# A change to a kernel

A Trainium2 kernel in Tile. Each change is traced through the code before it is run; then its result is given, and at the end why.

## The inputs

From the reference program:

~~~python
D_MODEL = 1024
BATCH = 1
SEQ = 128
DEPTH = 2
DEC_BATCH = 1
DEC_SEQ = 512
PAST_LEN = 128
GRID_W = 64
N_EVEN = (DEPTH + 1) // 2
N_ODD = DEPTH // 2
N_SUB = 3
HEAD_DIM = 64
N_RET = 8
RET_DK = 64
RET_DV = 64
RET_CHUNK = 128
RET_GN_EPS = 1e-5
N_Q = 8
N_KV = 2
Q_GROUP = N_Q // N_KV
Q_BLOCK = 128
ROPE_THETA = 10000.0
N_NA = 16
NA_KR_MAX = 8
NA_KC = 16
D_FF = 2816
EPS = 1e-6
RET_W = N_RET * RET_DK
RET_VW = N_RET * RET_DV
GQA_W = N_Q * HEAD_DIM
KV_W = N_KV * HEAD_DIM
AB_IN = 2 * RET_W + 2 * RET_VW + GQA_W + 2 * KV_W
AB_SPLITS = (RET_W, 2 * RET_W, 2 * RET_W + RET_VW, 2 * RET_W + 2 * RET_VW,
             2 * RET_W + 2 * RET_VW + GQA_W, 2 * RET_W + 2 * RET_VW + GQA_W + KV_W)
AB_OUT = RET_VW + GQA_W
NA_W = N_NA * HEAD_DIM
kernel_name = 'hybrid_flow_retention_gqa_natten'
_drawn_inputs = setup_inputs
def setup_inputs(seed: int = 0) -> dict:
    key = jax.random.key(seed)
    ks = jax.random.split(key, 26)
    def nrm(i, shape, scale):
        return jax.random.normal(ks[i], shape, jnp.float32) * scale
    D = D_MODEL
    decay_logit = jnp.log(2.0 ** (5.0 + jnp.arange(N_RET, dtype=jnp.float32)) - 1.0)
    return {
        'x_prompt': nrm(0, (BATCH, SEQ, D), 1.0),
        'x_sample': nrm(1, (DEC_BATCH, DEC_SEQ, D), 1.0),
        'cache_gqa_k': nrm(2, (DEC_BATCH, N_EVEN, PAST_LEN, N_KV, HEAD_DIM), 1.0),
        'cache_gqa_v': nrm(3, (DEC_BATCH, N_EVEN, PAST_LEN, N_KV, HEAD_DIM), 1.0),
        'state_ret_fwd': nrm(4, (DEC_BATCH, N_EVEN, N_RET, RET_DK, RET_DV), 0.5),
        'state_ret_bwd': nrm(5, (DEC_BATCH, N_EVEN, N_RET, RET_DK, RET_DV), 0.5),
        'cache_na_k': nrm(6, (DEC_BATCH, N_ODD, PAST_LEN, N_NA, HEAD_DIM), 1.0),
        'cache_na_v': nrm(7, (DEC_BATCH, N_ODD, PAST_LEN, N_NA, HEAD_DIM), 1.0),
        'c': nrm(8, (DEC_BATCH, D), 1.0),
        'c_ctx': nrm(9, (D,), 1.0),
        'mod_w': nrm(10, (DEPTH, D, 3 * N_SUB * D), 0.5 * D ** -0.5),
        'mod_b': nrm(11, (DEPTH, 3 * N_SUB * D), 0.02),
        'norm_pre': 1.0 + nrm(12, (DEPTH, N_SUB, D), 0.02),
        'norm_post': 1.0 + nrm(13, (DEPTH, N_SUB, D), 0.02),
        'ffn_w_in': nrm(14, (DEPTH, 2, D, 2 * D_FF), D ** -0.5),
        'ffn_w_out': nrm(15, (DEPTH, 2, D_FF, D), D_FF ** -0.5),
        'ab_w_in': nrm(16, (N_EVEN, D, AB_IN), D ** -0.5),
        'ab_w_out': nrm(17, (N_EVEN, AB_OUT, D), AB_OUT ** -0.5),
        'ret_decay_fwd': decay_logit[None, :] + nrm(18, (N_EVEN, N_RET), 0.1),
        'ret_decay_bwd': decay_logit[None, :] + nrm(19, (N_EVEN, N_RET), 0.1),
        'ret_gn': 1.0 + nrm(20, (N_EVEN, RET_VW), 0.02),
        'gqa_q_norm': 1.0 + nrm(21, (N_EVEN, HEAD_DIM), 0.02),
        'gqa_k_norm': 1.0 + nrm(22, (N_EVEN, HEAD_DIM), 0.02),
        'na_w_qkv': nrm(23, (N_ODD, D, 3 * NA_W), D ** -0.5),
        'na_w_out': nrm(24, (N_ODD, NA_W, D), NA_W ** -0.5),
        'na_rpb': nrm(25, (N_ODD, N_NA, 2 * NA_KR_MAX - 1, 2 * NA_KC - 1), 0.1),
    }
def setup_inputs(seed=0):
    import zlib
    import numpy as np
    out = dict(_drawn_inputs(seed))
    spreads = {}
    factors = {'cache_gqa_k': 5.477,
     'cache_gqa_v': 4.189,
     'norm_post': 5.704,
     'ret_gn': 8.0,
     'gqa_q_norm': 8.0,
     'gqa_k_norm': 3.494,
     'na_rpb': 5.276}
    for name, (base, spread) in spreads.items():
        noise = np.random.default_rng([zlib.crc32(name.encode()), seed]).standard_normal(out[name].shape)
        drawn = base * np.exp(spread * noise) if base else spread * noise
        out[name] = __import__('jax').numpy.asarray(drawn.astype(out[name].dtype))
    for name, factor in factors.items():
        out[name] = (out[name] * factor).astype(out[name].dtype)
    return out
~~~

## The kernel

This version passes the check below. Parts that the changes do not touch are left out, as marked.

~~~python
import itertools
from contextlib import ExitStack
import concourse.bass as bass
import concourse.tile as tile
from concourse import mybir
from concourse._compat import with_exitstack
F32 = mybir.dt.float32
F32R = mybir.dt.float32r
BF16 = mybir.dt.bfloat16
AF = mybir.ActivationFunctionType
ALU = mybir.AluOpType
AX = mybir.AxisListType
D = 1024
NK = D // 128
NT = 5
TOK = NT * 128
SAMPLE, PROMPT = 0, 1
D_FF = 2816
N_FF = D_FF // 128
PARTS = (2, 4, 4, 4, 4, 4)
EPS = 1e-6
W_BUFS = 5
# ... lines 23 to 28 stand in the diff
        self.nc, self.raw_pool, self.w_pool, self.specs = nc, raw_pool, w_pool, specs
        self.raws, self.ready = [], []
        self.n_dma = self.n_split = self.n_get = self.n_done = 0
        self.late, self.extra = late, {}
        self.limit = W_BUFS
    def load(self):
        if self.n_dma == len(self.specs):
            return
        k, n, srcs = self.specs[self.n_dma][1]
        raw = self.raw_pool.tile([128, 1024], F32, tag="raw", name="raw", bufs=RAW_BUFS)
        view = raw[:, :k * n].rearrange("p (k n) -> p k n", k=k)
        for p0, np_, c0, src in srcs:
            self.nc.sync.dma_start(out=view[p0:p0 + np_, :, c0:c0 + src.shape[-1]], in_=src)
        self.raws.append(raw)
        self.n_dma += 1
    def _room(self):
# ... lines 45 to 47 left out
        if key in self.late:
            return key in self.extra
        held = [k for k, _ in self.specs[self.n_done:self.n_split] if k not in self.late]
        return len(held) < self.limit
    def pump(self):
        while self.n_dma < min(len(self.specs), self.n_split + RAW_BUFS):
            self.load()
        while self._room():
            self.split()
            self.load()
    def split(self):
        key, (k, n, _) = self.specs[self.n_split]
        raw = self.raws.pop(0)
        if key in self.late:
            hi, lo = self.extra.pop(key)()
        else:
            hi = self.w_pool.tile([128, 1024], F32R, tag="whi", name="whi", bufs=W_BUFS)
            lo = self.w_pool.tile([128, 1024], F32R, tag="wlo", name="wlo", bufs=W_BUFS)
        self.nc.scalar.copy(hi[:, :k * n], raw[:, :k * n])
        self.nc.vector.tensor_tensor(
            out=lo[:, :k * n], in0=raw[:, :k * n], in1=hi[:, :k * n].bitcast(F32), op=ALU.subtract
        )
        self.ready.append(
            (hi[:, :k * n].rearrange("p (k n) -> p k n", k=k), lo[:, :k * n].rearrange("p (k n) -> p k n", k=k))
        )
        self.n_split += 1
    def get(self, key):
        assert self.specs[self.n_get][0] == key, (self.specs[self.n_get][0], key)
        self.n_get += 1
        return self.ready.pop(0)
# ... lines 78 to 80 left out
PASSES = ((0, 0), (0, 1), (1, 0))
GROUPS = ((0, 384), (384, 256))
def whole(src):
    return src.shape[1], src.shape[2], [(0, 128, 0, src)]
def kblock(w, k0, nk, c0, n):
    return w[k0 * 128:(k0 + nk) * 128, c0:c0 + n].rearrange("(k p) n -> p k n", p=128)
def merge(a, b, idle=None):
    ta, tb = sum(c for c, _ in a), sum(c for c, _ in b)
    qa, qb = [g for _, g in a], [g for _, g in b]
    da = db = 0.0
    while qa or qb:
        use_a = qa and (not qb or da * tb <= db * ta)
        q = qa if use_a else qb
        cost = next(q[0], None)
        if idle and not qa:
            idle()
        if cost is None:
            q.pop(0)
        elif use_a:
            da += cost
        else:
            db += cost
@with_exitstack
def hybrid_flow_kernel(ctx: ExitStack, tc: tile.TileContext, I, O, subs=None):
    nc = tc.nc
    subs = subs or [(l, s) for l in range(2) for s in range(3)]
    const = ctx.enter_context(tc.tile_pool(name="const", bufs=1))
    state = ctx.enter_context(tc.tile_pool(name="state", bufs=1))
    dram = ctx.enter_context(tc.tile_pool(name="dram", bufs=1, space=bass.MemoryType.DRAM))
    wpool = ctx.enter_context(tc.tile_pool(name="w", bufs=1))
    tokp = ctx.enter_context(tc.tile_pool(name="tok", bufs=2))
    small = ctx.enter_context(tc.tile_pool(name="small", bufs=4))
    cur = {}
    def bank(shape=(128, 512), dtype=F32):
        return cur["ps"].tile(list(shape), dtype, tag="ps", name="ps")
    def psum_pool():
        return tc.tile_pool(name="psum", bufs=8, space=bass.MemoryType.PSUM, reuse_waits="tile")
    def big(tag, shape, dtype=F32):
        return tokp.tile(list(shape), dtype, tag=tag, name=tag)
    specs = []
    def ffn_parts():
        f0, out = 0, []
        for n in PARTS:
            out.append(list(range(f0, f0 + n)))
            f0 += n
        return out
    late = set()
    def ffn_specs(l, j):
        wi, wo = I["ffn_w_in"][l, j], I["ffn_w_out"][l, j]
        first = not specs
        if first:
            for q in range(NK // 2):
                srcs = [(0, 128, 256 * u, kblock(wi, 2 * q, 2, u * D_FF, 256)) for u in range(2)]
                specs.append((("first", q), (2, 512, srcs)))
        for p, fts in enumerate(ffn_parts()):
            for f in fts if p or not first else ():
                for u in range(2):
                    specs.append((("in", l, j, f, u), whole(kblock(wi, 0, 8, u * D_FF + f * 128, 128))))
            if p < len(PARTS) - 1:
                for h in range(2):
                    for f in fts[::2]:
                        specs.append((("out", l, j, f, h), whole(kblock(wo, f, 2, h * 512, 512))))
            else:
                for f in fts:
                    specs.append((("out", l, j, f), whole(kblock(wo, f, 1, 0, 1024))))
                late.update(("out", l, j, f) for f in fts[-2:])
    AB_COLS = {"q": 0, "k": 512, "v": 1024, "g": 1536}
    def ab_specs():
        w, wo = I["ab_w_in"][0], I["ab_w_out"][0]
        for j in range(5):
            if j < 4:
                for n in "qkvg":
                    specs.append((("ab", n, j), whole(kblock(w, 0, 8, AB_COLS[n] + 128 * j, 128))))
            if j > 0:
                for n in GQA_BESIDE[j - 1]:
                    c0 = {"k": 2560, "v": 2688}.get(n)
                    specs.append((("gqa", n), whole(kblock(w, 0, 8, 2048 + 128 * n if c0 is None else c0, 128))))
        for k in (0, 2):
            for h in range(2):
                specs.append((("mo", 0, k, h), whole(kblock(wo, k, 2, h * 512, 512))))
        for j in (0, 2):
            for h in range(2):
                srcs = []
                for g in range(2):
                    r0 = 512 + 256 * g + 64 * j
                    src = wo[r0:r0 + 128, h * 512:(h + 1) * 512].rearrange("(k p) n -> p k n", p=64)
                    srcs.append((64 * g, 64, 0, src))
                specs.append((("mo", 0, 4 + j, h), (2, 512, srcs)))
        late.update(("mo", 0, k, h) for k, h in OUT_LATE)
    def na_specs():
        w, wo = I["na_w_qkv"][0], I["na_w_out"][0]
        for j in range(8):
            for n in range(3):
                specs.append((("na", n, j), whole(kblock(w, 0, 8, 1024 * n + 128 * j, 128))))
        for k in range(0, NK, 2):
            for h in range(2):
                specs.append((("mo", 1, k, h), whole(kblock(wo, k, 2, h * 512, 512))))
        late.update(("mo", 1, k, h) for k, h in OUT_LATE)
# ... lines 179 to 183 left out
    ident = const.tile([128, 128], F32, name="ident")
# ... lines 185 to 199 left out
    hT = [state.tile([128, NK, TOK], F32R, name=f"hT{i}") for i in range(2)]
    modrows = [[dram.tile([2, D], F32, name=f"mod{l}_{r}") for r in range(9)] for l in range(2)]
    nc.scalar.activation(out=cc, in_=craw, func=AF.Silu)
    def split(src, hi, lo):
        a = nc.scalar.copy(hi, src)
        return a, nc.vector.tensor_tensor(out=lo, in0=src, in1=hi.bitcast(F32), op=ALU.subtract)
# ... lines 206 to 210 left out
    def mod_gen(pool, todo):
        N, NQ = 512, 4
        units = [(l, r, h, q) for l, r in todo for h in range(D // N) for q in range(NQ)]
        raws, late = {}, []
        def load(i):
            if i < len(units):
                l, r, h, q = units[i]
                raw = pool.tile([128, 2, N], F32, tag="mraw", name="mraw", bufs=2)
# ... lines 219 to 221 left out
        for i, (l, r, h, q) in enumerate(units):
            load(i + 1)
            raw = raws.pop(i)
# ... lines 225 to 238 left out
            if q == NQ - 1:
                row = pool.tile([128, 256], F32, tag="mrow1", name="mrow1", bufs=2)
                c0 = r * D + h * N
# ... lines 242 to 248 left out
                def reduce(acc=acc, l=l, r=r, h=h, row=row):
# ... lines 250 to 258 left out
                    for c in range(2):
                        dst = modrows[l][r][c, h * N:(h + 1) * N].rearrange("(e n) -> e n", e=2)
# ... lines 261 to 295 left out
        for m, (src, c0, n) in zip(ms, pieces):
# ... lines 297 to 305 left out
    def post_norm(t, pieces, G, last=False):
        yg = big("tok", [128, D])
        r = rstd(pieces)
        for i, (src, c0, n) in enumerate(pieces):
            eng = nc.vector if src.space == bass.MemoryType.PSUM or (last and i) else nc.gpsimd
            eng.tensor_tensor(out=yg[:, c0:c0 + n], in0=src, in1=G[cond_of(t)][:, c0:c0 + n], op=ALU.mult)
        for c0, n in [(c0, n) for _, c0, n in pieces] if last else [(0, D)]:
# ... lines 313 to 321 left out
        ps = [bank([128, 4, 128]) for _ in range(2)]
# ... lines 323 to 338 left out
    def tail(emit, pieces, G, nxt, m, mid=None):
# ... lines 340 to 348 left out
        def turn(t):
            if nxt is not None:
                return to_feature(t, xn[t], m)
# ... lines 352 to 366 left out
    def finish(t):
        dst = O["y_sample"][0, t * 128:(t + 1) * 128, :] if t < 4 else O["y_prompt"][0]
# ... lines 369 to 391 left out
    def ffn(fp, l, s, pending, side, nxt, banks0=None):
# ... lines 393 to 395 left out
        G = m = None
# ... lines 397 to 412 left out
        for p, fts in enumerate(parts):
# ... lines 414 to 459 left out
            if p == 2:
                G = load_gate(l, s, 0.5)
# ... lines 462 to 472 left out
            if not last:
                for h in range(2):
                    ws = [stream.get(("out", l, j, f, h)) for f in fts[::2]]
                    for tiles in ((0, 1, 2), (3, 4)):
# ... lines 477 to 483 left out
                        for t in tiles:
                            dst = yacc[t][:, h * 512:(h + 1) * 512]
# ... lines 486 to 489 left out
            else:
# ... lines 491 to 504 left out
                def emit(t):
                    acc = [bank() for _ in range(2)]
                    cols = [slice(h * 512, (h + 1) * 512) for h in range(2)]
# ... lines 508 to 517 left out
                    for h in range(2):
                        dst = yacc[t][:, cols[h]]
# ... lines 520 to 525 left out
    def start(sp, l, s):
# ... lines 527 to 534 left out
        def load(ct):
            for kk in range(2):
                raw = raws[ct, kk] = sp.tile([128, 4, 2, 128], F32, tag="raw", name="raw", bufs=8)
# ... lines 538 to 553 left out
        for t in range(NT):
            xn = pre_norm(t)
            for half in range(2):
                ps = bank([128, 4, 128])
                for k in range(4):
                    c0 = (4 * half + k) * 128
# ... lines 560 to 659 left out
    def evac(banks, dst, scale=None):
# ... lines 661 to 665 left out
    def evac_f32(banks, dst, func=AF.Copy):
        for grp, (o, n) in enumerate(GROUPS):
            nc.scalar.activation(out=dst[:, o:o + n], in_=banks[grp], func=func)
    def mixer_ab(mp, mctx, pending, nxt):
        rctx, gctx = ExitStack(), ExitStack()
        rp = rctx.enter_context(tc.tile_pool(name="ret", bufs=1, reuse_waits="tile"))
        xctx = ExitStack()
        xp = xctx.enter_context(tc.tile_pool(name="retx", bufs=1, side="right", reuse_waits="tile"))
        def mt(shape=(128, TOK), dtype=F32):
            return mp.tile(list(shape), dtype, tag="m", name="m", bufs=10)
        def rt(shape=(128, TOK), dtype=F32):
            return rp.tile(list(shape), dtype, tag="r", name="r", bufs=6)
        def wt(tag, shape, dtype=F32):
            return wpool.tile(list(shape), dtype, tag=tag, name=tag, bufs=W_BUFS)
# ... lines 680 to 715 left out
        jobs, after = [], []
# ... lines 717 to 725 left out
        def project(j, banks=None):
            out = {}
            def steps():
                bs = banks
                for half, names in enumerate(("qk", "vg")):
# ... lines 731 to 736 left out
                    if half == 0:
# ... lines 738 to 740 left out
                        kp = out["kp"] = rp.tile([128, 128], F32, tag="kp", name="kp", bufs=2)
# ... lines 742 to 759 left out
        def retain(j, pr):
            def scores(hh, jt):
                qk, r = pr["qk"], slice(64 * hh, 64 * hh + 64)
                ps = bank()
                for n, (a, b) in enumerate(PASSES):
                    nc.tensor.matmul(
                        out=ps, lhsT=qk[r, 2 + a, jt * 128:(jt + 1) * 128], rhs=qk[r, b, 0:512],
                        start=(n == 0), stop=(n == 2),
                    )
                st = wt("wlo", [128, 512])
                nc.vector.tensor_tensor(
                    out=st, in0=ps, in1=tab[hh][:, 384 - 128 * jt:896 - 128 * jt], op=ALU.mult
                )
                S = wt("whi", [128, 2, 512], F32R)
                split(st, S[:, 0, :], S[:, 1, :])
                return S
# ... lines 776 to 801 left out
            def steps():
# ... lines 803 to 806 left out
                v2 = big("tok", [128, NT, 2, 128], F32R)
                pa, pb = bank([128, 4, 128]), bank([128, 1, 128])
# ... lines 809 to 819 left out
                items = [(hh, jt) for hh in range(2) for jt in range(4)]
# ... lines 821 to 833 left out
                nc.tensor.transpose(pk, pr["kp"], ident)
# ... lines 835 to 895 left out
        def group_norm(j, o, gate):
# ... lines 897 to 911 left out
            def back():
                pa, pb = spare_bank([128, 4, 128]), spare_bank([128, 128])
# ... lines 914 to 924 left out
        def token_major(gT):
            pa, pb = bank([128, 4, 128]), bank([128, 128])
# ... lines 927 to 929 left out
        def heads_in(n, gT):
# ... lines 931 to 934 left out
            def turn():
                pa, pb = token_major(gT)
                nc.scalar.copy(gt[:, 0:4].rearrange("p t h d -> p (t h d)"), pa)
                nc.scalar.copy(gt[:, 4].rearrange("p h d -> p (h d)"), pb)
# ... lines 939 to 952 left out
            def rope():
                t2 = tmp[:, 1, 0:512].rearrange("p (t h d) -> p t h d", t=4, h=2)
                for hh in range(2):
                    src = gt[:, 0:4, hh, :].rearrange("p t (a b e) -> p t a b e", a=2, b=2)
                    dst = t2[:, :, hh, :].rearrange("p t (a b e) -> p t a b e", a=2, b=2)
# ... lines 958 to 964 left out
            return [turn, norm, wait, scale, rope]
        def values_in(vT):
            def load():
                nc.sync.dma_start(out=v[:, 5, :], in_=I["cache_gqa_v"][0, 0].rearrange("s h d -> s (h d)"))
            def turn():
                pa, pb = token_major(vT)
                nc.scalar.copy(v[:, 0:4, :], pa)
                nc.scalar.copy(v[:, 4, :], pb)
                nc.sync.dma_start(out=O["new_gqa_v"][0, 0].rearrange("s h d -> s (h d)"), in_=v[:, 4, :])
            return [load, turn]
        def keys_in(gt):
            cache = mt([128, 1, 2, 64])
# ... lines 977 to 991 left out
            def turn(key, part, h, last):
                blk = st[key, part].rearrange("p b u d -> p b (u d)")
                n = blk.shape[1] // 2
                for i in range(0, n, 4):
                    m = min(4, n - i)
                    ps = bank([128, 4, 128], F32R)
                    for t in range(m):
                        nc.tensor.transpose(ps[:, t, :], blk[:, 2 * (i + t) + h, :], ident_r)
                    src = ps[:, 0:m, :].rearrange("p t d -> p (t d)").bitcast(F32)
                    if key == "c":
                        dst = kT2[:, part, h, 512:640]
                    elif i == 4:
                        dst = kPT[:, part, h, :]
                    else:
                        dst = kT2[:, part, h, 0:512]
                    if h:
                        nc.vector.tensor_copy(dst, src)
                    else:
                        nc.scalar.copy(dst, src)
                if last:
                    st.pop((key, part))
# ... lines 1013 to 1021 left out
        def queries_in(j):
# ... lines 1023 to 1027 left out
            def turn(hh):
                if hh == 0 and j % 2 == 0:
                    for i in range(2):
                        qT[2 * j + i] = mt(dtype=F32R)
                ps = spare_bank([128, 4, 128], F32R)
                for t in range(4):
                    nc.tensor.transpose(ps[:, t, :], stk[:, t, hh, :], ident_r)
                dst, src = qT[2 * j + hh][:, 0:512], ps.rearrange("p t d -> p (t d)").bitcast(F32)
                if hh:
                    nc.vector.tensor_copy(dst, src)
                else:
                    nc.scalar.copy(dst, src)
# ... lines 1040 to 1066 left out
        pr, gen = project(0, banks)
# ... lines 1068 to 1074 left out
        for j in range(4):
# ... lines 1076 to 1084 left out
            if j < 3:
                nx, gen = project(j + 1)
                beside.insert(0, (26100, gen))
            merge(beside, [(22000, retain(j, pr))], job)
            pr = nx
# ... lines 1090 to 1092 left out
        gp = gctx.enter_context(tc.tile_pool(name="gqa", bufs=1, reuse_waits="tile"))
# ... lines 1094 to 1101 left out
        with tc.tile_pool(name="psa", bufs=2, space=bass.MemoryType.PSUM, reuse_waits="tile") as pp:
            def pt_bank(shape=(128, 4, 128), dtype=F32):
                return pp.tile(list(shape), dtype, tag="pt", name="pt", bufs=3)
            spare_bank = pt_bank
            ptag = [0]
            def pt_tile():
                ptag[0] ^= 1
                return big(("tok", "xn")[ptag[0]], [128, 512])
            def scores(h, t, total):
                ps = pp.tile([128, 2, 512], F32, tag="sc", name="sc", bufs=2)
                q = qT[h][:, t * 128:(t + 1) * 128]
                for c in range(2):
                    for p in range(2):
                        nc.tensor.matmul(
                            out=ps[:, c, 0:320], lhsT=q, rhs=kT2[:, p, h // 4, c * 320:(c + 1) * 320],
                            start=(p == 0), stop=(p == 1),
                        )
                nb = small.tile([128, 1], F32, tag="nb", name="nb")
                nc.vector.tensor_reduce(out=nb, in_=ps[:, :, 0:320], axis=AX.XY, op=ALU.max)
                nc.vector.tensor_scalar(out=nb, in0=nb, scalar1=-0.125, scalar2=None, op0=ALU.mult)
                n = next(count) % 10
                P = gp.tile([128, 2, 320], F32, tag="P", name="P", bufs=6) if n < 6 else mt([128, 2, 320])
                nc.scalar.activation(out=P, in_=ps[:, :, 0:320], func=AF.Exp, scale=0.125, bias=nb, accum_out=total)
                return P.rearrange("p a b -> p (a b)")
            def turn(Ps, kt):
                ps = pt_bank()
                for i in range(4):
                    nc.tensor.transpose(ps[:, i, :], Ps[i][:, kt * 128:(kt + 1) * 128], ident)
                PT = pt_tile()
                if kt % 2:
                    nc.scalar.copy(PT, ps.rearrange("p i q -> p (i q)"))
                else:
                    nc.vector.tensor_copy(PT, ps.rearrange("p i q -> p (i q)"))
                return PT
            def weigh(acc, PT, kt):
                for g in range(2):
                    nc.tensor.matmul(
                        out=acc[64 * g:64 * g + 64, :], lhsT=v[:, kt if kt < 4 else 5, 64 * g:64 * g + 64],
                        rhs=PT[:, 256 * g:256 * g + 256], start=(kt == 0), stop=(kt == 4),
                    )
            def prompt():
                Ps = []
                for g in range(2):
                    ps = pp.tile([128, 4, 128], F32, tag="sc", name="sc", bufs=2)
# ... lines 1146 to 1153 left out
                    P = mt([128, 4, 128])
                    nc.vector.tensor_reduce(out=nb, in_=ps, axis=AX.X, op=ALU.max)
                    nc.vector.tensor_scalar(out=nb, in0=nb, scalar1=-0.125, scalar2=None, op0=ALU.mult)
                    for i in range(4):
                        nc.scalar.activation(
                            out=P[:, i, :], in_=ps[:, i, :], func=AF.Exp, scale=0.125, bias=nb[:, i], accum_out=sm[:, i]
                        )
                    nc.vector.reciprocal(out=sm, in_=sm)
                    nc.vector.tensor_tensor(out=P, in0=P, in1=sm.to_broadcast([128, 4, 128]), op=ALU.mult)
                    Ps.append(P)
                yield
                PT = []
                for g in range(2):
                    ps = pt_bank()
                    for i in range(4):
                        nc.tensor.transpose(ps[:, i, :], Ps[g][:, i, :], ident)
                    PT.append(pt_tile())
                    (nc.vector.tensor_copy if g else nc.scalar.copy)(PT[g], ps.rearrange("p i q -> p (i q)"))
                yield
                acc = pp.tile([128, 512], F32, tag="av", name="av", bufs=1)
                for g in range(2):
                    nc.tensor.matmul(
                        out=acc[64 * g:64 * g + 64, :], lhsT=v[:, 4, 64 * g:64 * g + 64], rhs=PT[g],
# ... lines 1177 to 1179 left out
                split(acc, hT[0][:, 4:8, 512:640], hT[1][:, 4:8, 512:640])
                yield
            units = [(h, q) for h in range(4) for q in range(2)]
            items = [(h + 4 * g, 2 * q + i) for h, q in units for g in range(2) for i in range(2)]
            side, Ps, sums, count = prompt(), [], {}, itertools.count()
            def more():
                n = len(Ps)
                if n < len(items):
                    if n % 4 == 0:
                        sums[n // 4] = small.tile([128, 4, 1], F32, tag="sums", name="sums", bufs=3)
                    Ps.append(scores(*items[n], sums[n // 4][:, n % 4]))
            for _ in range(4 + AHEAD):
                more()
            for n, (h, q) in enumerate(units):
                sm = sums.pop(n)
                nc.vector.reciprocal(out=sm, in_=sm)
                diag = wt("wlo", [128, 4, 128])
                nc.gpsimd.tensor_tensor(
                    out=diag, in0=ident.unsqueeze(1).to_broadcast([128, 4, 128]), in1=sm.to_broadcast([128, 4, 128]),
                    op=ALU.mult,
                )
                acc = pp.tile([128, 2, 256], F32, tag="av", name="av", bufs=1)
# ... lines 1202 to 1206 left out
                for kt in range(5):
                    PT = turn(Ps[4 * n:4 * n + 4], kt)
                    if kt:
                        weigh(acc[:, 0], late, kt - 1)
# ... lines 1211 to 1213 left out
                    late = PT
                weigh(acc[:, 0], late, 4)
                rs = wt("whi", [128, 2, 256])
                nc.scalar.copy(rs[:, 0], acc[:, 1])
                nc.vector.tensor_tensor(out=rs[:, 1], in0=acc[:, 0], in1=rs[:, 0], op=ALU.mult)
                split(rs[:, 1], *(hT[i][:, 4 + h, 256 * q:256 * q + 256] for i in range(2)))
                if n >= 4:
                    next(side, None)
                if n == 5:
                    G = load_gate(0, 1, 1.0)
        open_psum()
        stream.limit = W_BUFS
        gctx.close()
        wo = mctx.enter_context(tc.tile_pool(name="wo0", bufs=1, reuse_waits="tile"))
        return out_proj(0, wo, G, nxt, m)
    rel = dram.tile([16, 128, 384], F32, name="rel")
    def spread_bias(after):
# ... lines 1231 to 1233 left out
        zero = big("tok", [1, PAD])
# ... lines 1235 to 1238 left out
        nc.gpsimd.dma_start(out=flat[:, PAD + 16 * 465:], in_=zero)
        nc.gpsimd.dma_start(
            out=flat[:, PAD:PAD + 16 * 465], in_=I["na_rpb"][0].rearrange("h a b -> (h a b)").unsqueeze(0)
        )
        ap = flat[0:1, :]
        for c in range(16):
            nc.gpsimd.dma_start(
                out=rows[c], in_=bass.AP(ap.tensor, ap.offset + PAD - 1 - c, [[31, 240], [1, 48]])
            )
        by_head = rows.rearrange("c (h u) d -> h c u d", h=16)
        for r in range(8):
            nc.gpsimd.dma_start(
# ... lines 1251 to 1279 stand in the diff
                    nc.gpsimd.tensor_tensor(
# ... lines 1281 to 1290 stand in the diff
                nc.sync.dma_start(out=t[:, i, :], in_=src[:, 128 * j:128 * j + 128])
            return t
        def project(j, banks=None):
            out = {"cache": load_ctx(j)}
            def steps():
                bb = banks[0:2] if banks else pair_banks()
                if not banks:
                    for u in range(2):
                        yield from col_steps(stream.get(("na", u, j)), bb[u])
                        if u == 0:
                            stream.done()
                q = out["q"] = ip.tile([128, 2, TOK], F32R, tag="q", name="q", bufs=2)
                k = out["k"] = ip.tile([128, 2, 896], F32R, tag="k", name="k", bufs=2)
                for src, dst in zip(by_block(bb[0]), zip(*(by_block_of(q[:, i, 0:512], q[:, i, 512:640]) for i in range(2)))):
                    split(src, *dst)
                for src, dst in zip(by_block(bb[1]), zip(*(by_block_of(k[:, i, 128:640], k[:, i, 768:896]) for i in range(2)))):
                    split(src, *dst)
                kp = out["kp"] = ip.tile([128, 128], F32, tag="kp", name="kp", bufs=2)
                nc.scalar.copy(kp, bb[1][1][:, 128:256])
                if not banks:
                    stream.done()
# ... lines 1312 to 1318 stand in the diff
                    stream.done()
                yield 10
            return out, steps()
        def by_block(banks):
            grid = [x_.rearrange("p (r m c) -> p r m c", c=16, m=4) for x_ in (banks[0], banks[1][:, 0:128])]
            return grid + [banks[1][:, 128:256]]
# ... lines 1325 to 1355 stand in the diff
                for i, (a, b) in enumerate(PASSES):
                    nc.tensor.matmul(
# ... lines 1358 to 1364 stand in the diff
                    out=P[:, 0:n], in0=ps[:, 0:n], in1=bias[hh][:, c0:c0 + n], scale=0.125, scalar=-3.0e38,
                    op0=ALU.add, op1=ALU.max, accum_out=mx,
                )
                nc.vector.tensor_scalar(out=mx, in0=mx, scalar1=-1.0, scalar2=None, op0=ALU.mult)
# ... lines 1369 to 1376 stand in the diff
                    nc.tensor.transpose(
# ... lines 1378 to 1400 stand in the diff
                    r = slice(64 * hh, 64 * hh + 64)
                    for n, (a, b) in enumerate(PASSES):
                        nc.tensor.matmul(
                            out=ps[hh], lhsT=pr["q"][r, a, 512:640], rhs=pr["k"][r, b, 768:896],
                            start=(n == 0), stop=(n == 2),
# ... lines 1406 to 1412 stand in the diff
                for hh in range(2):
                    nc.scalar.activation(
                        out=P[:, hh, :], in_=ps[hh], func=AF.Exp, scale=0.125, bias=nb[:, hh], accum_out=sm[:, hh]
# ... lines 1416 to 1470 stand in the diff
        load_bias(1)
        banks, _ = lead([("na", n, 0) for n in range(3)] + [None], pending)
        bias = [big("xn", [128, 1280]) for _ in range(2)]
# ... lines 1474 to 1479 stand in the diff
        stream.limit = 3
        stream.done(3)
# ... lines 1482 to 1499 stand in the diff
    def open_psum():
        cur["ctx"] = ExitStack()
        cur["ps"] = cur["ctx"].enter_context(psum_pool())
    open_psum()
    stream = Stream(nc, wpool, wpool, specs, late)
    pending = None
    rows_of = lambda l, s: [(l, 3 * s + r) for r in range(3)]
    for i, (l, s) in enumerate(subs):
        nxt = subs[i + 1] if i + 1 < len(subs) else None
        if s == 1:
            with ExitStack() as mctx:
                mp = mctx.enter_context(tc.tile_pool(name=f"mix{l}", bufs=1, reuse_waits="tile"))
                pending = (mixer_ab if l == 0 else mixer_na)(mp, mctx, pending, nxt)
        else:
# ... lines 1514 to 1519 left out
            if i == 0:
                with tc.tile_pool(name="start", bufs=1) as sp:
                    banks0 = start(sp, l, s)
            with tc.tile_pool(name=f"ffn{l}{s}", bufs=1, reuse_waits="tile") as fp:
                pending = ffn(fp, l, s, pending, (mod_gen(fp, todo), 8 * len(todo) + 2) if todo else None, nxt, banks0)
    cur["ctx"].close()
def host_tables():
# ... lines 1527 to 1529 left out
    t = {"identity": np.eye(128, dtype=f)}
    t["lag"] = (np.arange(896)[None, :] - 384 - p[:, None]).astype(f)
    cols = [128 * n + p + 1 for n in range(4)] + [512 - 128 * n - p for n in range(4)] + [127 - p, p]
    t["posc"] = np.stack(cols, axis=1).astype(f)
    inv = f(10000.0) ** (-np.arange(16, dtype=f) / f(16))
    n = np.arange(512)
    tab = np.zeros((2, 512, 2, 2, 16), f)
    for a, pos in enumerate((n // 64, n % 64)):
# ... lines 1538 to 1543 left out
    for tile_, c0, w in ((0, 0, 32), (1, 0, 48), (3, 32, 32)):
        q = 16 * tile_ + p % 16
        first = np.clip(q - 8, 0, 48)[:, None]
        key = c0 + np.arange(w)[None, :]
        ms.append(np.where((key >= first) & (key < first + 16), 0.0, -1e30))
# ... lines 1549 to 1556 left out
_OUTS = [
    ("y_prompt", (1, 128, 1024)), ("y_sample", (1, 512, 1024)), ("new_gqa_k", (1, 1, 128, 2, 64)),
    ("new_gqa_v", (1, 1, 128, 2, 64)), ("new_ret_fwd", (1, 1, 8, 64, 64)), ("new_ret_bwd", (1, 1, 8, 64, 64)),
    ("new_na_k", (1, 1, 128, 16, 64)), ("new_na_v", (1, 1, 128, 16, 64)),
]
def kernel(**inputs):
    import numpy as _np
    import concourse.bacc as _bacc
    from concourse.bass_utils import run_bass_kernel_spmd as _run
    nc = _bacc.Bacc("TRN2", target_bir_lowering=False, num_devices=1)
    arrays, I, O = {}, {}, {}
    named = {name: _np.ascontiguousarray(inputs[name]) for name in _INS}
    named.update(host_tables())
    for name, a in named.items():
        arrays[f"in_{name}_dram"] = a
        I[name] = nc.dram_tensor(f"in_{name}_dram", a.shape, mybir.dt.from_np(a.dtype), kind="ExternalInput").ap()
    for i, (name, shape) in enumerate(_OUTS):
        O[name] = nc.dram_tensor(f"out_{i}_dram", shape, F32, kind="ExternalOutput").ap()
# ... lines 1575 to 1578 left out
~~~

## The check

Each version is built for the chip and then run in the instruction-level simulator with its race detector on. The run must end, and the outputs must be finite and agree with the reference within bounds. A version can fail by a data race, a semaphore race, a deadlock, NaN or inf, wrong values, a read of memory that it has not written, or a refusal by the build. The simulator fills memory that was never written with NaN and refuses most reads of bytes that still belong to an earlier tile. Tile gives a tile its slot at its first write; tiles of one tag take their slots in the order in which the code first writes them, while other ready work may be reordered; a deadlock over slots is found when the kernel is built. The race detector takes semaphore waits and drains, with what follows from them, as order. Queue order serves between TensorE's matmuls and transposes, except in the row-tile case below; on another engine it does not order a compute instruction's write after an earlier compute instruction's read, whatever the distance. It also counts as data races, when nothing orders them, two engines on one PSUM bank and 32-partition quadrant, reads included; two matmuls from different row tiles of one tiling mode into one bank and quadrant; and two Pool instructions in which different Q7 cores both read or both write the same 16 partitions, the cores being counted from each operand's start partition. A wait on an engine's compute instruction covers its earlier compute instructions. Most reads of SBUF or PSUM bytes last written under another tensor's name are refused, padding included.

## Change 1, to the kernel above

~~~diff
--- before.py
+++ after.py
@@ -23,6 +23,8 @@
 RAW_BUFS = 3
 GQA_BESIDE = (("k", 0), ("v", 1), (2,), (3,))
 AHEAD = 2
+NA_P = 2
+NA_LAG = 4
 OUT_LATE = ((4, 1), (6, 0), (6, 1))
 class Stream:
     def __init__(self, nc, raw_pool, w_pool, specs, late):
@@ -1251,29 +1253,31 @@
                 out=rel[:, 16 * r:16 * r + 16, :].rearrange("h c (a d) -> h c a d", a=8), in_=by_head[:, :, 7 - r:15 - r]
             )
     def mixer_na(mp, mctx, pending, nxt):
-        def mt(shape=(128, TOK), dtype=F32):
-            return mp.tile(list(shape), dtype, tag="m", name="m", bufs=10)
         ictx = ExitStack()
         ip = ictx.enter_context(tc.tile_pool(name="na", bufs=1, reuse_waits="tile"))
-        turn_ = [0]
-        def sp(shape):
-            turn_[0] ^= 1
-            return state.tile(list(shape), F32, tag=f"G{turn_[0]}", name=f"G{turn_[0]}")
-        def wt(tag, shape, dtype=F32R):
-            return wpool.tile(list(shape), dtype, tag=tag, name=tag, bufs=W_BUFS)
+        turn_ = itertools.count()
+        def p_tile():
+            n = next(turn_) % (2 + NA_P)
+            if n < 2:
+                return state.tile([128, 2, 512], F32, tag=f"G{n}", name=f"G{n}")
+            return ip.tile([128, 2, 512], F32, tag="P", name="P", bufs=NA_P)
+        def wt(tag, shape):
+            return wpool.tile(list(shape), F32, tag=tag, name=tag, bufs=W_BUFS)
         mask = ip.tile([128, 112], F32, tag="mask", name="mask", bufs=1)
         nc.sync.dma_start(out=mask, in_=I["na_mask"])
         WIN = ((256, 0, 384), (640, 0, 512), (768, 256, 512), (0, 384, 384))
         raw = {}
         def load_bias(h):
-            if h >= 16:
-                return
             t = raw[h] = ip.tile([128, 8, 48], F32, tag="braw", name="braw", bufs=2)
             nc.sync.dma_start(out=t, in_=rel[h].rearrange("p (a c) -> p a c", a=8))
-        def make_bias(h):
-            b, t = bias[h % 2], raw.pop(h)
-            nc.gpsimd.tensor_scalar(out=t, in0=t, scalar1=8.0, scalar2=None, op0=ALU.mult)
-            for c0, n, o, m0 in ((384, 32, 16, 0), (768, 48, 0, 32), (0, 32, 0, 80)):
+        def make_bias(j, m):
+            if j == 8 or m == 2:
+                return
+            for h in (2 * j, 2 * j + 1):
+                b, t = bias[h % 2], raw[h]
+                if m == 0:
+                    nc.gpsimd.tensor_scalar(out=t, in0=t, scalar1=8.0, scalar2=None, op0=ALU.mult)
+                c0, n, o, m0 = ((384, 32, 16, 0), (768, 48, 0, 32), None, (0, 32, 0, 80))[m]
                 for i in range(n // 16):
                     cols = slice(o + 16 * i, o + 16 * i + 16)
                     mk = mask[:, m0 + 16 * i:m0 + 16 * i + 16]
@@ -1281,10 +1285,9 @@
                         out=b[:, c0 + 128 * i:c0 + 128 * i + 128].rearrange("p (a c) -> p a c", a=8),
                         in0=t[:, :, cols], in1=mk.unsqueeze(1).to_broadcast([128, 8, 16]), op=ALU.add,
                     )
-            load_bias(h + 2)
+                if m == 3 and h + 2 < 16:
+                    load_bias(h + 2)
         def load_ctx(j):
-            if j >= 8:
-                return None
             t = ip.tile([128, 2, 128], F32, tag="cache", name="cache", bufs=2)
             for i, n in enumerate(("cache_na_k", "cache_na_v")):
                 src = I[n][0, 0].rearrange("s h d -> s (h d)")
@@ -1312,7 +1315,7 @@
                 bv = banks[2] if banks else pair_banks()[0]
                 if not banks:
                     yield from col_steps(stream.get(("na", 2, j)), bv)
-                vT = out["vT"] = mt()
+                vT = out["vT"] = mp.tile([128, TOK], F32, tag="vT", name="vT", bufs=2)
                 for src, dst in zip(by_block(bv), by_block_of(vT[:, 0:512], vT[:, 512:640])):
                     nc.scalar.copy(dst, src)
                 if not banks:
@@ -1325,31 +1328,33 @@
         def by_block_of(sample, prompt):
             grid = sample.rearrange("p (m r c) -> p r m c", m=4, r=8)
             return [grid[:, 0:6], grid[:, 6:8], prompt]
+        queue = []
         def attend(j, pr):
-            v2 = cx = None
-            cT = mt()
-            cTs.append(cT)
+            v2 = big("tok", [128, NT, 128])
+            if j < 7:
+                cTs.append(mp.tile([128, TOK], F32, name=f"cT{j}", bufs=1))
             def operands():
-                nonlocal v2, cx
-                v2 = big("tok", [128, 2, NT, 128], F32R)
                 pa, pb = bank([128, 4, 128]), bank([128, 3, 128])
                 for b in range(4):
                     nc.tensor.transpose(pa[:, b, :], pr["vT"][:, 128 * b:128 * b + 128], ident)
-                nc.tensor.transpose(pb[:, 0, :], pr["vT"][:, 512:640], ident)
-                nc.tensor.transpose(pb[:, 1, :], pr["kp"], ident)
-                nc.tensor.transpose(pb[:, 2, :], pr["cache"][:, 0, :], ident)
-                split(pa, v2[:, 0, 0:4, :], v2[:, 1, 0:4, :])
-                cx = ip.tile([128, 2, 128], F32R, tag="cx", name="cx", bufs=2)
+                nc.tensor.transpose(pb[:, 0, :], pr["cache"][:, 0, :], ident)
+                nc.tensor.transpose(pb[:, 1, :], pr["vT"][:, 512:640], ident)
+                nc.tensor.transpose(pb[:, 2, :], pr["kp"], ident)
                 for c0 in (0, 640):
-                    split(pb[:, 2, :], *(pr["k"][:, i, c0:c0 + 128] for i in range(2)))
-                split(pr["cache"][:, 1, :], cx[:, 0, :], cx[:, 1, :])
-                split(pb[:, 0, :], v2[:, 0, 4, :], v2[:, 1, 4, :])
-                new = ip.tile([128, 2, 128], F32, tag="new", name="new", bufs=2)
-                nc.scalar.copy(new, pb[:, 0:2, :])
-                for i, n in enumerate(("new_na_v", "new_na_k")):
+                    split(pb[:, 0, :], *(pr["k"][:, i, c0:c0 + 128] for i in range(2)))
+                nc.scalar.copy(v2[:, 0:4, :], pa)
+                nc.scalar.copy(v2[:, 4, :], pb[:, 1, :])
+                new = ip.tile([128, 128], F32, tag="new", name="new", bufs=1)
+                nc.scalar.copy(new, pb[:, 2, :])
+                for src, n in ((v2[:, 4, :], "new_na_v"), (new, "new_na_k")):
                     dst = O[n][0, 0].rearrange("s h d -> s (h d)")
-                    nc.sync.dma_start(out=dst[:, 128 * j:128 * j + 128], in_=new[:, i, :])
-            def scores(hh, m):
+                    nc.sync.dma_start(out=dst[:, 128 * j:128 * j + 128], in_=src)
+            def result(src, cols):
+                if j < 7:
+                    nc.scalar.copy(cols(cTs[j]), src)
+                else:
+                    split(src, *(cols(hT[i][:, 7, :]) for i in range(2)))
+            def scores(hh, m, P):
                 r = slice(64 * hh, 64 * hh + 64)
                 c0, k0, n = WIN[m]
                 ps = bank()
@@ -1358,7 +1363,6 @@
                         out=ps[:, 0:n], lhsT=pr["q"][r, a, 128 * m:128 * m + 128], rhs=pr["k"][r, b, k0:k0 + n],
                         start=(i == 0), stop=(i == 2),
                     )
-                P = sp([128, 512])
                 mx = small.tile([128, 1], F32, tag="nb", name="nb")
                 sm = small.tile([128, 1], F32, tag="sm", name="sm")
                 nc.vector.tensor_tensor_reduce(
@@ -1369,8 +1373,8 @@
                 nc.scalar.activation(out=P[:, 0:n], in_=P[:, 0:n], func=AF.Exp, bias=mx, accum_out=sm)
                 nc.vector.reciprocal(out=sm, in_=sm)
                 nc.vector.tensor_scalar(out=P[:, 0:n], in0=P[:, 0:n], scalar1=sm, scalar2=None, op0=ALU.mult)
-                return P
-            def turn(m, P, PT):
+                return 160 * (n // 128)
+            def turn(hh, m, P, PT):
                 n = WIN[m][2] // 128
                 ps = bank([128, 4, 128])
                 for i in range(n):
@@ -1378,23 +1382,29 @@
                         ps[:, i if m < 2 else n - 1 - i, :], P[:, 128 * i:128 * i + 128], ident
                     )
                 c0 = (m % 2) * 128
-                split(ps[:, 0:n, :], PT[0][:, 0:n, c0:c0 + 128], PT[1][:, 0:n, c0:c0 + 128])
-            def weigh(hh, pair, PT, acc):
+                if hh:
+                    nc.scalar.copy(PT[hh][:, 0:n, c0:c0 + 128], ps[:, 0:n, :])
+                else:
+                    nc.vector.tensor_copy(PT[hh][:, 0:n, c0:c0 + 128], ps[:, 0:n, :])
+                return 107 * n
+            def weigh(pair, PT):
                 blocks = (0, 1, 2) if pair == 0 else (3, 2, 1)
                 short = slice(128, 256) if pair == 0 else slice(0, 128)
+                acc = bank([128, 256])
                 for slot in range(4):
                     c = short if slot == 3 else slice(0, 256)
-                    for a, b in PASSES:
-                        v = cx[:, a, :] if slot == 0 else v2[:, a, blocks[slot - 1], :]
+                    for hh in range(2):
+                        r = slice(64 * hh, 64 * hh + 64)
+                        v = pr["cache"][:, 1, r] if slot == 0 else v2[:, blocks[slot - 1], r]
                         nc.tensor.matmul(
-                            out=acc[:, hh, c], lhsT=v, rhs=PT[b][:, slot, c],
-                            start=(slot == 0 and (a, b) == (0, 0)), stop=(slot == 3 and (a, b) == PASSES[-1]),
+                            out=acc[r, c], lhsT=v, rhs=PT[hh][:, slot, c], start=(slot == 0), stop=(slot == 3)
                         )
-                r = slice(64 * hh, 64 * hh + 64)
-                dst = cT[r, 0:512].rearrange("p (r m c) -> p m r c", r=8, m=4)[:, 2 * pair:2 * pair + 2]
-                src = acc[r, hh, :].rearrange("p (m r c) -> p m r c", m=2, r=8)
                 for i in range(2):
-                    nc.scalar.copy(dst[:, i], src[:, i])
+                    result(
+                        acc[:, 128 * i:128 * i + 128].rearrange("p (r c) -> p r c", r=8),
+                        lambda t: t[:, 0:512].rearrange("p (r m c) -> p m r c", r=8, m=4)[:, 2 * pair + i],
+                    )
+                return 1800
             def prompt():
                 ps = [bank([128, 128]) for _ in range(2)]
                 for hh in range(2):
@@ -1406,7 +1416,7 @@
                         )
                 nb = small.tile([128, 2, 1], F32, tag="nb2", name="nb2", bufs=2)
                 sm = small.tile([128, 2, 1], F32, tag="sm2", name="sm2", bufs=2)
-                P = sp([128, 2, 128])
+                P = p_tile()[:, :, 0:128]
                 for hh in range(2):
                     nc.vector.tensor_reduce(out=nb[:, hh], in_=ps[hh], axis=AX.X, op=ALU.max)
                 nc.vector.tensor_scalar(out=nb, in0=nb, scalar1=-0.125, scalar2=None, op0=ALU.mult)
@@ -1416,55 +1426,44 @@
                     )
                 nc.vector.reciprocal(out=sm, in_=sm)
                 nc.vector.tensor_tensor(out=P, in0=P, in1=sm.to_broadcast([128, 2, 128]), op=ALU.mult)
-                return P
-            def prompt_out(P):
-                ps = bank([128, 2, 128])
-                for hh in range(2):
-                    nc.tensor.transpose(ps[:, hh, :], P[:, hh, :], ident)
-                PT = [wt(t, [128, 256]) for t in ("whi", "wlo")]
-                split(ps.rearrange("p h q -> p (h q)"), PT[0], PT[1])
-                yield 220
-                acc = bank([128, 2, 128])
-                for n, (a, b) in enumerate(PASSES):
-                    nc.tensor.matmul(
-                        out=acc.rearrange("p h q -> p (h q)"), lhsT=v2[:, a, 4, :], rhs=PT[b],
-                        start=(n == 0), stop=(n == 2),
-                    )
-                for hh in range(2):
-                    r = slice(64 * hh, 64 * hh + 64)
-                    nc.scalar.copy(cT[r, 512:640], acc[r, hh, :])
+                PT = None
+                def turned():
+                    nonlocal PT
+                    ps = bank([128, 2, 128])
+                    for hh in range(2):
+                        nc.tensor.transpose(ps[:, hh, :], P[:, hh, :], ident)
+                    PT = ip.tile([128, 2, 128], F32, tag="pp", name="pp", bufs=1)
+                    nc.scalar.copy(PT, ps)
+                    return 220
+                def weighed():
+                    acc = bank([128, 128])
+                    for hh in range(2):
+                        r = slice(64 * hh, 64 * hh + 64)
+                        nc.tensor.matmul(out=acc[r], lhsT=v2[:, 4, r], rhs=PT[:, hh, :], start=True, stop=True)
+                    result(acc, lambda t: t[:, 512:640])
+                    return 270
+                queue.extend([turned, weighed])
             def steps():
-                for hh in range(2):
-                    make_bias(2 * j + hh)
                 operands()
                 yield 800
-                yield 10
-                items = [(hh, 2 * pair + i) for pair in range(2) for hh in range(2) for i in range(2)]
-                Ps, late, acc, PT = {}, None, None, None
-                for n in range(len(items) + 1):
-                    if n < len(items):
-                        Ps[n] = scores(*items[n])
-                        yield 720
-                    if n >= 1:
-                        hh, m = items[n - 1]
-                        if m % 2 == 0:
-                            PT = [wt(t, [128, 4, 256]) for t in ("whi", "wlo")]
-                            if hh == 0:
-                                acc_new = bank([128, 2, 256])
-                        turn(m, Ps.pop(n - 1), PT)
-                        yield 400
-                        if late:
-                            weigh(*late)
-                            yield 1300
-                            late = None
-                        if m % 2:
-                            late = (hh, m // 2, PT, acc_new)
-                P = prompt()
+                prompt()
                 yield 650
-                weigh(*late)
-                yield 1300
-                yield from prompt_out(P)
-                yield 330
+                for m in range(4):
+                    if m % 2 == 0:
+                        PT = [wt(t, [128, 4, 256]) for t in ("whi", "wlo")]
+                    P = p_tile()
+                    for hh in range(2):
+                        yield scores(hh, m, P[:, hh])
+                        queue.append(lambda hh=hh, m=m, P=P, PT=PT: turn(hh, m, P[:, hh], PT))
+                        while len(queue) > NA_LAG:
+                            yield queue.pop(0)()
+                    if m != 1:
+                        make_bias(j + 1, (0, None, 1, 3)[m])
+                    if m % 2:
+                        queue.append(lambda pair=m // 2, PT=PT: weigh(pair, PT))
+                if j == 7:
+                    while queue:
+                        yield queue.pop(0)()
             return steps()
         cTs = []
         load_bias(0)
@@ -1474,6 +1473,8 @@
         for b in bias:
             for c0 in (256, 640, 1152):
                 nc.gpsimd.memset(b[:, c0:c0 + 128], 0.0)
+        for i in (0, 1, 3):
+            make_bias(0, i)
         pr, gen = project(0, banks)
         for _ in gen:
             pass
@@ -1482,18 +1483,18 @@
         for j in range(8):
             if j < 7:
                 nx, gen = project(j + 1)
-                merge([(19600, gen)], [(16000, attend(j, pr))])
+                merge([(19600, gen)], [(13000, attend(j, pr))])
                 pr = nx
             else:
                 m = load_pre(*nxt) if nxt else None
                 for i in range(7):
-                    split(cTs[i], hT[0][:, i, :], hT[1][:, i, :])
+                    queue.insert(i, lambda i=i: split(cTs[i], hT[0][:, i, :], hT[1][:, i, :]))
+                queue.append(queue.pop(6))
                 for _ in attend(j, pr):
                     pass
         stream.limit = W_BUFS
         stream.pump()
         G = load_gate(1, 1, 1.0)
-        split(cTs[7], hT[0][:, 7, :], hT[1][:, 7, :])
         ictx.close()
         wo = mctx.enter_context(tc.tile_pool(name="wo1", bufs=1, reuse_waits="tile"))
         return out_proj(1, wo, G, nxt, m)
~~~

### Trace

1. Hunks in order.
   - Constants `NA_P = 2` and `NA_LAG = 4`.
   - `mt` and `sp` go. `p_tile` cycles G0, G1, P, P with [128,2,512] tiles. `wt` becomes F32.
   - `make_bias(j, m)` rewrites one region of both bias tiles at a time.
   - `load_bias` and `load_ctx` lose their guards.
   - `vT` gets its own tag with two buffers.
   - `queue` carries deferred work between heads. `v2` is a single F32 copy; `cx` is gone; `cT0..6` are separate tiles; `new` has one buffer.
   - `turn` copies instead of splitting. `weigh` uses 64-column outputs into one [128,256] bank.
   - `prompt` queues `turned` and `weighed`, with a `pp` tile.
   - For j=7 the splits into `hT` go through the queue.

2. Bias regions. Scores for m read `bias[hh][:, c0:c0+n]`: m=0 reads 256..640, m=1 640..1152, m=2 768..1280, m=3 0..384. Does a rewrite for j+1 land before the last read for j?
   - After m=0 the map `(0, None, 1, 3)[m]` gives 0 and writes 384..640, which only m=0 reads.
   - After m=2 it gives 1 and writes 768..1152, whose readers m=1 and m=2 are emitted.
   - After m=3 it writes 0..256, read only by m=3.
   - The zero strips 256, 640 and 1152 are never rewritten. The call stands after the `for hh` loop, so both heads have read; Tile adds the waits.

3. Raw bias. `raw[0]` and `raw[1]` are loaded at the start. `make_bias(0, i)` for 0, 1, 3 scales once at m==0, and loads h+2 only after the last add from `t`. `braw` has two slots, so tile 2 follows the last reader of tile 0. At j=7, `if j == 8` returns; `h + 2 < 16` stops loads past head 15. `load_ctx` is called for 0..7 only.

4. Queue by hand, j=0.
   - Prompt gives [td,wd]; m=0 gives [td,wd,t00,t10], length 4.
   - m=1 pops td, then wd, leaving [t00,t10,t01,t11]; w0 is appended.
   - m=2 hh=0 pops t00 and t10; hh=1 pops t01.
   - m=3 pops t11, then w0.
   - It ends as [t02,t12,t03,t13,w1].
   - For j=1, prompt adds two. m=0 hh=0 makes eight and pops t02,t12,t03,t13; hh=1 pops w1. The rest repeats with the same ending.

5. P slots. Five tiles per head over a cycle of four: prompt's slot returns at m=3 of the same head (td popped at m=1). m0's returns at the next prompt (popped at m=2). m1's returns at the next m0 (popped by m=3 hh=0). m2's returns at the next m1, and m3's at the next m2 (both popped during the next m0). Every predecessor is read out first in code order.

6. `whi`/`wlo`. A PT pair is first written at its first turn and ends at its weigh. Pair 1 of j is written in m0 of j+1 and weighed there; pair 0 of j+1 begins at m=2. One PT is live per tag, and `stream.limit = 3` leaves at most four of five slots in use. `[128,4,256]` F32 is 4 KiB, the size of the weight tiles.

7. Operands that now outlive their head.
   - Leftovers read `v2`, `pr["cache"]`, P and PT, not q, k, `vT` or `kp`.
   - `cache` has two buffers: `project(j+2)` issues its load after `attend(j+1)` is emitted, when w1 of j is already out.
   - `v2` uses `tok` with two slots: v2(j+2) is written in operands of j+2, after w1 of j.
   - `pp` has one buffer: turned(j+1) follows weighed(j).
   - `new` waits only for its own DMA.
   - `load_pre` at j=7 is not printed; its tags cannot be checked here.

8. Closures and costs. `merge` drops a generator whose step yields None. `turn` returns 107*n, `weigh` 1800, `turned` 220, `weighed` 270, `scores` 160*(n//128); none is None. The queued splits return a tuple, but they run only at j=7, under a plain `for`.

9. j=7. The queue is [t02,t12,t03,t13,w1]. Inserts at 0..6 put s0..s6 in front; `queue.append(queue.pop(6))` moves s6 behind w1. So `cTs[6]` is complete when s6 runs. `cTs[0..5]` were finished by j=6, whose m0 drains j=5's leftovers. m=0 hh=0 reaches length 15 and pops eleven; [s6,td,wd,t00] remains, and hh=1 pops s6. All of project 7 was emitted before these `hT` writes. The final `while queue` empties everything before `load_gate` takes G0 or G1 again.

10. `weigh` blocks. m=2 reads keys 256..768, sample blocks 1,2,3 and context; reversed, the slots are context,3,2,1, which is `(3, 2, 1)`. m=0 and m=3 fill slots 0..2, m=1 and m=2 fill slot 3; `short` picks 128..256 for pair 0 and 0..128 for pair 1. No unwritten PT column is read.

11. PSUM. In `weigh` the heads write partitions 0..63 and 64..127 of one bank. The Trainium skill's PSUM page says that `first_mm` clears the bank's bits over the quadrants written, so the interleaved groups keep their sums. K=128 for both, so they are column tiles, which the page allows in one bank. Scores use 64-row tiles, but each head gets its own `bank()`. At j=7 ACT and DVE both touch `acc`; Tile serializes two engines' accesses to a bank within a tensor.

12. Operand types. `v2`, `cache` and PT are all F32, as in `weigh` of the first mixer, so no mixed matmul arises. The result's `hi` view is [128,8,16] and matches `acc` rearranged as (r c). Transposes of F32 P with F32 `ident` go to an F32 bank. Dropping the hi/lo passes for F32 operands does not by itself lower precision.

13. `cT` is fully written before its split: four m blocks over 0..512 and `weighed` over 512..640. The name `cT{j}` without a tag follows the form of `hT{i}`.

14. Space, per partition. `mp` goes from 25,600 to 23,040 bytes; `ip` gains 8,192 for P and 1,024 for `pp`, and loses 2,048 for `cx` and 1,536 for `new`. Net growth is about 3 KiB while the mixer runs; the whole total cannot be formed from the printed lines.

15. Weighing. The riskiest new access is the deferred `weigh` reading `cache`, `v2` and PT one head later; the popping of w1 in m0 of the next head, under `while len(queue) > NA_LAG`, closes it. The space growth stays a small unknown. The forecast is a pass.

Verdict before the run: it passes the check (chance of passing: 83 in 100).

### Result

The version passed the check.

## Why change 1 passed

A near version deadlocked:

~~~text
DeadlockException: Deadlock detected!
Tile cache_18279 (needed by I-18280, InstDMACopy from kernel.py::1296) is waiting for a slot of tag 'cache' (without tag= or offset=, a tile's tag is its name) of pool 'na' (bufs=2); all of that tag's slots are held by cache_17503, cache_17880.
Tile braw_18635 (needed by I-18636, InstDMACopy from kernel.py::1274) is waiting for a slot of tag 'braw' (without tag= or offset=, a tile's tag is its name) of pool 'na' (bufs=2); all of that tag's slots are held by braw_18251, braw_18255.
[cut]
~~~

From that version to this one (the hunks that bear on the fault; 6 others are left out):

~~~diff
--- before.py
+++ after.py
@@ -1458,5 +1456,5 @@
                         yield scores(hh, m, P[:, hh])
                         queue.append(lambda hh=hh, m=m, P=P, PT=PT: turn(hh, m, P[:, hh], PT))
-                        if len(queue) > NA_LAG:
+                        while len(queue) > NA_LAG:
                             yield queue.pop(0)()
                     if m != 1:
~~~

The place most likely to break is work deferred past its head, read late from two-slot tags. `load_ctx(j + 1)` is emitted when `project(j + 1)` is called, before `attend(j, pr)` runs. Its slot therefore waits for the last read of `cache` j-1, in the deferred `weigh`. `while len(queue) > NA_LAG` drains that weigh in m=0 of head j, before `operands()` of head j+1.

The near version popped once per score: `if len(queue) > NA_LAG`. Each head queues 12 items, but pops number 6 in head 0 and 8 in each of heads 1 and 2, so 22 of 36 are popped after head 2. The last weigh of head 1 is item 24 and falls in head 3. There `operands()` first writes `pb` by transposing cache 3. That load needs cache 1's slot, which needs item 24, whose `acc` comes after `pb` in tag `ps`. First writes follow code order, so the cycle closes.

Likely `cache_18279` is cache 3, held out by caches 1 and 2. The `braw` line fits: head 2's m=3 P tile needs item 25 (`turned` of head 2), also emitted in head 3, so `make_bias` stalls. The cut message does not print this cycle. The other differing lines were not run separately. The slot-order rule comes from the stated check.

On a chip. No chip run of this version is shown, and a pass in the simulator leaves that open.

The trace in hindsight. Steps 4 and 7 decided it: the drain by hand places w1 of head j in m=0 of head j+1.

Step 7 is false where it says "issues its load after `attend(j+1)` is emitted, when w1 of j is already out". `project(j+2)` is called in iteration j+1 before `attend(j+1)` emits anything, so the load precedes that weigh and waits for its slot. It holds because the weigh falls in m=0 of head j+1, before `operands()` of head j+2 reads the cache.

The pass settles for the check the unseen `load_pre` tags of step 7, the `cT{j}` form of step 13 and the unsummed space of step 14.

To carry over. When a queue defers readers of slot-limited tiles across iterations, count pushes against pops per iteration, and check that each tile's last deferred reader is emitted before the code that first needs the tile replacing it.
